# A change to a kernel

A Trainium2 kernel in raw Bass. Each change is traced through the code before it is run; then its result is given, and at the end why.

## The inputs

From the reference program:

~~~python
D_MODEL = 1024
BATCH = 1
SEQ = 512
DEPTH = 1
CONV_GROUPS = 8
ATTN_HEADS = 8
HEAD_DIM = D_MODEL // (CONV_GROUPS + ATTN_HEADS)
CONV_WIDTH = CONV_GROUPS * HEAD_DIM
ATTN_WIDTH = ATTN_HEADS * HEAD_DIM
MIX_WIDTH = CONV_WIDTH + ATTN_WIDTH
IN_WIDTH = 3 * CONV_WIDTH + 3 * ATTN_WIDTH
CONV_K = 3
MOBA_BLOCK = 256
MOBA_TOPK = 3
ATTN_Q_CHUNK = 64
PEER_HEADS = 8
PEER_NKEYS = 128
PEER_N_EXPERTS = PEER_NKEYS * PEER_NKEYS
PEER_DKEY = 256
PEER_TOPK = 16
PEER_TOKEN_CHUNK = 128
NORM_EPS = 1e-6
NEG_INF = -1e30
kernel_name = "hybrid_conv_moba_peer_block"
_drawn_inputs = setup_inputs
def setup_inputs(seed: int = 0) -> dict:
    key = jax.random.key(seed)
    ks = jax.random.split(key, 16)
    D = D_MODEL
    def nrm(k, shape, scale):
        return jax.random.normal(k, shape, jnp.float32) * scale
    return {
        "x": nrm(ks[0], (BATCH, SEQ, D), 1.0),
        "c": nrm(ks[1], (BATCH, D), 1.0),
        "ada_w": nrm(ks[2], (DEPTH, D, 6 * D), 0.5 * D ** -0.5),
        "ada_b": nrm(ks[3], (DEPTH, 6 * D), 0.02),
        "mix_pre_gain": 1.0 + nrm(ks[4], (DEPTH, D), 0.02),
        "mix_post_gain": 1.0 + nrm(ks[5], (DEPTH, D), 0.02),
        "w_in": nrm(ks[6], (DEPTH, D, IN_WIDTH), D ** -0.5),
        "conv_w": nrm(ks[7], (DEPTH, CONV_K, CONV_WIDTH), CONV_K ** -0.5),
        "group_gain": 1.0 + nrm(ks[8], (DEPTH, MIX_WIDTH), 0.02),
        "w_out": nrm(ks[9], (DEPTH, MIX_WIDTH, D), MIX_WIDTH ** -0.5),
        "ffn_pre_gain": 1.0 + nrm(ks[10], (DEPTH, D), 0.02),
        "ffn_post_gain": 1.0 + nrm(ks[11], (DEPTH, D), 0.02),
        "peer_wq": nrm(ks[12], (DEPTH, D, PEER_HEADS * PEER_DKEY), D ** -0.5),
        "peer_keys": nrm(ks[13], (DEPTH, PEER_HEADS, 2, PEER_NKEYS, PEER_DKEY // 2), (PEER_DKEY // 2) ** -0.5),
        "peer_u": nrm(ks[14], (DEPTH, PEER_N_EXPERTS, D), D ** -0.5),
        "peer_v": nrm(ks[15], (DEPTH, PEER_N_EXPERTS, D), D ** -0.5),
    }
def setup_inputs(seed=0):
    import zlib
    import numpy as np
    out = dict(_drawn_inputs(seed))
    spreads = {}
    factors = {}
    for name, (base, spread) in spreads.items():
        noise = np.random.default_rng([zlib.crc32(name.encode()), seed]).standard_normal(out[name].shape)
        drawn = base * np.exp(spread * noise) if base else spread * noise
        out[name] = __import__('jax').numpy.asarray(drawn.astype(out[name].dtype))
    for name, factor in factors.items():
        out[name] = (out[name] * factor).astype(out[name].dtype)
    return out
~~~

## The kernel

This version passes the check below. Parts that the changes do not touch are left out, as marked.

~~~python
from contextlib import ExitStack
import numpy as np
import concourse.bass as bass
from concourse import mybir
from concourse.alu_op_type import AluOpType as ALU
ACT = mybir.ActivationFunctionType
F32 = mybir.dt.float32
F16 = mybir.dt.float16
BF16 = mybir.dt.bfloat16
U32 = mybir.dt.uint32
AX = mybir.AxisListType
P = 128
D = 1024
T = 512
KC = D // P
TT = T // P
HD = 64
NCONV = 4
NHEAD = 8
PH = 8
NK = 128
K16 = 16
NE = NK
EPS = 1e-6
NEG = -1e30
LOG_EXP_TABLES = 6
W_SCALE = 256.0
G_SCALE = 64.0
UNSCALE = 1.0 / W_SCALE
Y_UNSCALE = 1.0 / (W_SCALE * G_SCALE)
PG1, PG1P, PGG, PG2, PG2P, PB, PCW = 0, 8, 16, 24, 32, 40, 88
NPAR = 88 + 3 * NCONV
SH1, SC1, GT1, SH2, SC2, GT2 = (8 * j for j in range(6))
WIN_ORDER = list(range(12, 24)) + [t for j in range(NCONV) for t in (4 + j, 8 + j, j)]
NORM_ORDER = (0, 4, 1, 5, 2, 6, 7, 3)
SUM_STEP = (10, 12, 19, 21, 28, 29, 37, 38)
STEPS = SUM_STEP[-1] + 4
PAIRS = [("ada", 2 * j) for j in range(8)]
# ... lines 39 to 45 left out
STAT_MIX = 2 * KC
STAT2 = 2 * KC + 1
SLOTS = 4
RING = 4
SPLIT0 = {"win": 0, "wout": 24, "wq": 32, "u": 48, "v": 48 + NE}
PAIR_AT = {p: n for n, p in enumerate(PAIRS)}
ADA_SEEN = {}
# ... lines 53 to 57 left out
UNITS = TT * PH
GTOK = 8
GCH = T // GTOK
G0 = UNITS + 8
GBLK = 64
NV_S0 = SPLIT0["v"]
class Chain:
    def __init__(self, eng, sem):
        self.eng, self.sem, self.base, self.n = eng, sem, 0, 0
    def mark(self, ins):
        self.n += 1
        ins.then_inc(self.sem, 1)
        return self.n
    def settle(self, n=None):
        self.eng.wait_ge(self.sem, self.base + (self.n if n is None else n))
    def link(self, ins):
        self.mark(ins)
        self.settle()
    def enter(self, it, steps):
        self.start, self.base, self.n = self.n, it * steps + self.n, 0
    def leave(self, steps, times):
        assert self.n == steps, (self.n, steps)
        self.base, self.n = 0, self.start + steps * times
def build(nc, xT, c_row, par, ada, win, wout, wq, keys, u, v, out):
    a_dram = nc.dram_tensor("act_spill", (NE, P, T), F32, kind="Internal").ap()
    g_dram = nc.dram_tensor("gate_spill", (T // GBLK, P, NK, GBLK), F32, kind="Internal").ap()
    with ExitStack() as ctx:
        def sb(name, shape, dt=F32):
            return ctx.enter_context(nc.sbuf_tensor(name, shape, dt))
        def sem(name):
            return ctx.enter_context(nc.semaphore(name))
        bank = [ctx.enter_context(nc.psum_tensor(f"bank{b}", [P, 512], F32)) for b in range(8)]
# ... lines 90 to 95 left out
        y_sb = sb("y_sb", [P, KC, T])
        big = sb("big", [P, 16384])
        par_sb = sb("par_sb", [P, NPAR])
# ... lines 99 to 116 left out
        def carve(at, shape):
            n = int(np.prod(shape))
            v_ = big[:, at:at + n]
            names = " ".join(f"a{j}" for j in range(len(shape)))
            if len(shape) > 1:
                v_ = v_.rearrange(f"p ({names}) -> p {names}", **{f"a{j}": s for j, s in enumerate(shape)})
            return v_, at + n
        x_rstd, _ = carve(0, (KC, T))
        mix_out, _ = carve(0, (KC, T))
# ... lines 126 to 130 left out
        gcT, at = carve(at, (2, T))
        conv_in, at = carve(at, (4, T + 2))
        probs, at = carve(at, (2, T))
        probsT, at = carve(at, (2, T))
# ... lines 135 to 146 left out
        assert at <= 16384
        y16 = y_sb[:, :, :].rearrange("p a b -> p (a b)").bitcast(F16).rearrange("p (a b) -> p a b", a=KC)
        y_hi, y_lo = y16[:, :, 0:T], y16[:, :, T:2 * T]
        negmax = sb("negmax", [P, 2])
# ... lines 151 to 162 left out
        onehot16 = sb("onehot16", [P, 2, 2, 256])
        sel_i = y_sb[:, 6:8, :]
        sel_v = sb("sel_v", [P, UNITS * K16])
        sel_sum = sb("sel_sum", [P, UNITS])
# ... lines 167 to 169 left out
        scal = sb("scal", [P, 2, 4, GTOK])
        oh = y_sb[:, :, :].rearrange("p a b -> p (a b)").bitcast(F16)
        oh_b = oh[:, 0:2048].rearrange("p (r t n) -> p r t n", r=2, t=GTOK)
        oh_h = oh[:, 2048:4096].rearrange("p (r t n) -> p r t n", r=2, t=GTOK)
# ... lines 174 to 179 left out
        s_hi = sem("hi_ready")
        s_lo = sem("lo_ready")
        s_tile = sem("tile_done")
        s_evac = [sem(f"tile_evacuated{j}") for j in range(2)]
        s_c = sem("c_in")
        s_silu = sem("silu_ready")
# ... lines 186 to 188 left out
        s_stat = sem("squares_summed")
        s_sqd = sem("square_to_add_ready")
        s_sqadd = sem("squares_added")
        s_gsum = sem("group_sum_copied")
# ... lines 193 to 242 left out
        PRIMED = 1
        TWO_FREE = 2
        block = ctx.enter_context(nc.Block())
        def apart(eng):
            eng.sem_inc(s_apart, 1)
        def landed(eng, kind, i):
            p = PAIR_AT[(kind, i - i % 2)]
            eng.wait_ge(s_stage[p % SLOTS], 16 * (p // SLOTS + 1))
            return stage[:, p % SLOTS, i % 2, :]
        def landed8(eng, pair0, it, j):
            eng.wait_ge(s_stage[j // 2 % SLOTS], it * 16 + 16 * (pair0 // SLOTS + j // 8 + 1))
            return stage[:, j // 2 % SLOTS, j % 2, :]
        @block.sync
        def _(sp):
            sp.dma_start(par_sb[:, :], par).then_inc(s_par, 16)
            sp.dma_start(silu_c, c_row.to_broadcast([P, D])).then_inc(s_c, 16)
            sp.dma_start(x_sb[:, :, :], xT).then_inc(s_x, 16)
            src = {"ada": ada, "win": win, "wout": wout}
            def load_pair(slot, chunks):
                sp.dma_start(stage[:, slot, :, :], chunks.rearrange("n p f -> p n f")).then_inc(s_stage[slot], 16)
            def freed(p):
                kind, i = PAIRS[p]
                if kind == "ada":
                    sp.wait_ge(s_ada, ADA_SEEN[p])
                else:
                    sp.wait_ge(s_lo, SPLIT0[kind] + i + 2)
# ... lines 269 to 276 left out
            def load_next(w, row, s0, s):
                sp.wait_ge(s_lo, s0 + 2 * s + 2)
                load_pair(s, w[bass.ds(row + 2 * s, 2)])
# ... lines 280 to 283 left out
            def spill_a(c, j):
                sp.wait_ge(s_gelu, c + 1)
                sp.dma_start(a_dram[bass.ds(c, 1)].rearrange("n p t -> p (n t)"),
                             a_out[:, j, :]).then_inc(s_aout[j], 16)
            def group(it, after, row):
                for half in range(2):
                    for s in (2 * half, 2 * half + 1):
                        load_next(after, row, it * 8 + SPLIT0["u"], s)
                    for j in range(4):
                        spill_a(it * 8 + 4 * half + j, j)
            def store_gates(blk, b):
                for r in range(2):
                    sp.wait_ge(s_gev[r], blk * 8 + 8 + PRIMED)
                sp.dma_start(g_dram[bass.ds(blk, 1)].rearrange("n p i t -> p (n i t)"),
                             gate_buf[:, b, :, :].rearrange("p i t -> p (i t)")).then_inc(s_gout[b], 16)
# ... lines 299 to 306 left out
            def load_ag(c, j):
                sp.dma_start(a_in[:, j, :], a_dram[bass.ds(c, 1)].rearrange("n p t -> p (n t)")
                             ).then_inc(s_agin[j], 16)
                sp.dma_start(g_in[:, j, :].rearrange("p (b t) -> p b t", b=T // GBLK),
                             g_dram[:, :, bass.ds(c, 1), :].rearrange("b p i t -> p b (i t)")
                             ).then_inc(s_agin[j], 16)
            def v_group(it, last):
                for half in range(2):
                    if not last:
                        for s in (2 * half, 2 * half + 1):
                            load_next(v, it * 8 + 8, it * 8 + SPLIT0["v"], s)
                    if not (last and half):
                        for j in range(4):
                            sp.wait_ge(s_w32, it * 8 + 4 * half + j + 1)
                            load_ag(it * 8 + 4 * half + 4 + j, j)
# ... lines 322 to 337 left out
        def _(pool):
# ... lines 339 to 353 left out
            ch.link(pool.iota(iota16[:, :], pattern=[[1, K16]], base=0, channel_multiplier=0,
                              allow_small_or_imprecise_dtypes=True))
            pool.memset(conv_in[:, :, 0:2], 0.0).then_inc(s_const, 1)
            pool.wait_ge(s_x, 16)
            pool.wait_ge(s_rstd, 1)
            for kc in range(KC):
                pool.tensor_tensor(out=x_rstd[:, kc, :], in0=x_sb[:, kc, :], in1=rstd[:, 0, :], op=ALU.mult
                                   ).then_inc(s_xr, 1)
            for m, y in enumerate(NORM_ORDER):
                if y < NCONV:
                    i = 12 + 3 * y + 2
                    pool.wait_ge(s_evac[i % 2], i // 2 + 1)
                else:
                    pool.wait_ge(s_ya, y - NCONV + 1)
                pool.wait_ge(s_stat, KC + m - 1)
                pool.tensor_tensor(out=sq[:, m % 2, :], in0=y_sb[:, y, :], in1=y_sb[:, y, :], op=ALU.mult
                                   ).then_inc(s_sq, 1)
            for kc in range(1, KC, 2):
                pool.wait_ge(s_res, kc + 1)
                pool.tensor_tensor(out=x_sb[:, kc, :], in0=x_sb[:, kc, :], in1=tmp[:, 1, :], op=ALU.add
                                   ).then_inc(s_x1[1], 1)
            pool.sem_inc(s_seli, TWO_FREE)
            key_rows = all_i[:, :, :, :].rearrange("p t h k -> p (t h) k")
            steps = 2 * 4
            with pool.Fori(0, UNITS // 2) as it:
                ch.enter(it, steps)
                for r in range(2):
                    pool.wait_ge(s_rank, it * 2 + r + 1)
                    hot = onehot16[:, r, :, :].rearrange("p h (k a) -> p h k a", k=K16)
                    ch.link(pool.tensor_tensor(
                        out=hot, in0=hot,
                        in1=key_rows[:, bass.ds(it * 4 + 2 * r, 2), :].unsqueeze(2).to_broadcast([P, 2, K16, K16]),
                        op=ALU.mult))
                    for w in (8, 4, 2):
                        ch.link(pool.tensor_tensor(out=hot[:, :, :, 0:w], in0=hot[:, :, :, 0:w],
                                                   in1=hot[:, :, :, w:2 * w], op=ALU.add))
                    pool.tensor_tensor(out=sel_i[:, :, bass.ds(it * (2 * K16) + K16 * r, K16)].unsqueeze(3),
                                       in0=hot[:, :, :, 0:1], in1=hot[:, :, :, 1:2], op=ALU.add
                                       ).then_inc(s_seli, 1)
            ch.leave(steps, UNITS // 2)
            pool.wait_ge(s_idx, 1)
            with pool.Fori(0, GCH // 2) as it:
                for r in range(2):
# ... lines 397 to 402 left out
                    for t in range(GTOK):
                        ins = pool.tensor_scalar(oh_b[:, r, t, :], iota_f[:, :], scal[:, r, 1, t:t + 1], None,
                                                 ALU.is_equal)
                    ins.then_inc(s_ohb, 1)
            for kc in range(1, KC, 2):
                pool.wait_ge(s_fres, kc + 1)
                pool.tensor_tensor(out=y_f[:, kc, :], in0=x_sb[:, kc, :], in1=tmp[:, 1, :], op=ALU.add
                                   ).then_inc(s_fin2[1], 1)
        @block.scalar
        def _(act):
            ch = Chain(act, s_act)
            def hi(s, piece):
                act.activation(w_hi[:, s % RING, :, :].rearrange("p a b -> p (a b)"), piece, ACT.Copy,
                               scale=W_SCALE).then_inc(s_hi, 1)
            def hi_at(s):
                if s < SPLIT0["wq"]:
                    kind = "win" if s < SPLIT0["wout"] else "wout"
                    piece = landed(act, kind, s - SPLIT0[kind])
                else:
                    piece = landed8(act, WQ_PAIR0, 0, s - SPLIT0["wq"])
                if s >= RING:
                    act.wait_ge(s_tile, s - RING + 1)
                hi(s, piece)
            def log_exp_tables():
                act.add_instruction(mybir.InstLoadActFuncSet(
                    name=nc.get_next_instruction_name(), engine=mybir.EngineType.Activation, ins=[], outs=[],
                    act_func_set_id=LOG_EXP_TABLES))
            def square(m, src, scale=1.0):
                if m >= 2:
                    act.wait_ge(s_stat, m - 1)
                return act.activation(sq[:, m % 2, :], src, ACT.Square, scale=scale)
            def square_to_add(norm, i, src, scale=1.0):
                if i >= 2:
                    act.wait_ge(s_sqadd, (KC - 2) * norm + max(1, i - 2))
                elif norm == 0:
                    act.wait_ge(s_stat, 2 * KC)
                return act.activation(sq[:, i % 2, :], src, ACT.Square, scale=scale)
            def inverse_root(r, m, src, width):
                act.wait_ge(s_stat, m + 1)
                if r:
                    act.wait_ge(s_rused, r - 1)
                act.activation(rstd[:, r % 2, :], src, ACT.Ln, bias=eps_sb[:, :],
                               scale=1.0 / width).then_inc(s_log, 1)
                act.wait_ge(s_log, r + 1)
                act.activation(rstd[:, r % 2, :], rstd[:, r % 2, :], ACT.Exp, scale=-0.5).then_inc(s_rstd, 1)
            for r in range(2):
                act.sem_inc(s_gev[r], PRIMED)
            act.wait_ge(s_c, 16)
            act.activation(silu_c, silu_c, ACT.Silu).then_inc(s_silu, 1)
# ... lines 452 to 460 left out
            for kc in range(KC):
                act.wait_ge(s_xr, kc + 1)
                act.activation(act_hi[:, kc, :], x_rstd[:, kc, :], ACT.Identity, bias=mod[:, SH1 + kc:SH1 + kc + 1],
                               scale=amul[:, 0, kc:kc + 1]).then_inc(s_acthi, 1)
                if kc in (3, 6):
                    hi_at(2 + kc // 6)
            for i in range(12):
                act.wait_ge(s_tile, i + 1)
                src = bank[i % 2][:, :]
                if i < 4:
                    ins = act.activation(qT[:, i, :], src, ACT.Copy, scale=UNSCALE * HD ** -0.5)
                elif i < 8:
                    ins = act.activation(kT[:, i - 4, :], src, ACT.Copy, scale=UNSCALE)
                else:
                    if i >= 10:
                        act.wait_ge(s_vtr, i - 9)
                    ins = act.activation(vT[:, i % 2, :], src, ACT.Copy, scale=UNSCALE)
                ins.then_inc(s_evac[i % 2], 1)
                hi_at(i + RING)
            for k in range(STEPS):
                if k >= 11 and (k - 11) % 8 == 0 and k < 36:
                    pair = (k - 11) // 8
                    act.wait_ge(s_pv, 8 * pair + 8)
                    act.activation(y_sb[:, NCONV + pair, :], bank[6][:, :], ACT.Copy).then_inc(s_ya, 1)
                if 2 <= k <= UNITS + 1:
                    n, b = k - 2, k % 2
                    w = P * (n % TT + 1)
                    act.wait_ge(s_ptr, n + 1)
                    if n >= 2:
                        act.wait_ge(s_pv, n - 1)
                    act.activation(probsT[:, b, 0:w], bank[4 + b][:, 0:w], ACT.Copy).then_inc(s_pT, 1)
                if k < UNITS:
                    n, b = k, k % 2
                    w = P * (n % TT + 1)
                    act.wait_ge(s_nmax, n + 1)
                    if n >= 2:
                        act.wait_ge(s_ptr, n - 1)
                    act.activation(probs[:, b, 0:w], bank[2 + b][:, 0:w], ACT.Exp, bias=negmax[:, b:b + 1],
                                   accum_out=psum_row[:, b:b + 1]).then_inc(s_exp, 1)
                if k % 3 == 2 and k < 36:
                    i = 12 + k // 3
                    if i % 3 == 0:
                        act.wait_ge(s_tile, i + 1)
                        if i >= 18:
                            act.wait_ge(s_evac[(i - 5) % 2], (i - 5) // 2 + 1)
                        act.activation(gcT[:, i // 3 % 2, :], bank[i % 2][:, :], ACT.Copy,
                                       scale=UNSCALE).then_inc(s_evac[i % 2], 1)
                    hi_at(i + RING)
                for m in range(KC):
                    if k == SUM_STEP[m]:
                        act.wait_ge(s_stat, KC + m + 1)
                        act.wait_ge(s_rused, m // 2 + 1)
                        act.activation(rstd[:, m % 2, :], bank[7][:, :], ACT.Copy).then_inc(s_gsum, 1)
                        if m % 2:
                            act.wait_ge(s_gsum, m + 1)
                            act.activation(rstd[:, :, :], rstd[:, :, :], ACT.Ln, bias=eps_sb[:, :], scale=1.0 / HD
                                           ).then_inc(s_log, 1)
                            act.wait_ge(s_log, m // 2 + 2)
                            act.activation(rstd[:, :, :], rstd[:, :, :], ACT.Exp, scale=-0.5).then_inc(s_rstd, 1)
                    if m % 2 and k == SUM_STEP[m] + 2:
                        for n in (m - 1, m):
                            act.wait_ge(s_act32, n + 1)
                            act.activation(y_hi[:, NORM_ORDER[n], :], tmp[:, n % 2, :], ACT.Copy
                                           ).then_inc(s_acthi, 1)
            for i in range(KC):
                act.wait_ge(s_tile, 24 + i + 1)
                act.activation(mix_out[:, i, :], bank[i % 2][:, :], ACT.Copy, scale=UNSCALE)
                square_to_add(0, i, bank[i % 2][:, :], UNSCALE).then_inc(s_evac[i % 2], 1)
                act.wait_ge(s_evac[i % 2], (24 + i) // 2 + 1)
                act.sem_inc(s_sqd, 1)
                hi_at(24 + i + RING)
            inverse_root(5, STAT_MIX, bank[5][:, :], D)
            for kc in range(KC):
                act.wait_ge(s_x1[kc % 2], kc // 2 + 1)
                square(STAT2 + kc, x_sb[:, kc, :]).then_inc(s_sq, 1)
            inverse_root(6, STAT2 + KC - 1, bank[6][:, :], D)
            for kc in range(KC):
                act.wait_ge(s_act32, KC + kc + 1)
                act.activation(act_hi[:, kc, :], tmp[:, kc % 2, :], ACT.Identity,
                               bias=mod[:, SH2 + kc:SH2 + kc + 1]).then_inc(s_acthi, 1)
            with act.Fori(0, 2) as it:
                for j in range(8):
                    act.wait_ge(s_tile, it * 8 + 32 + j + 1)
                    act.wait_ge(s_ps[j % 2], it * 4 + j // 2 + PRIMED)
                    act.activation(pq[:, j % 2, :], bank[j % 2][:, :], ACT.Copy, scale=UNSCALE
                                   ).then_inc(s_evac[j % 2], 1)
                    hi(32 + j + RING, landed8(act, WQ_PAIR0, it, j + RING))
            def gelu(c, it, j, first=False):
                act.wait_ge(s_tile, c + SPLIT0["u"] + 1)
                if not (first and j < 4):
                    act.wait_ge(s_aout[j % 4], it * 32 + 16 * (j // 4))
                act.activation(a_out[:, j % 4, :], bank[j % 2][:, :], ACT.Gelu_apprx_tanh,
                               scale=UNSCALE).then_inc(s_gelu, 1)
                hi(j, landed8(act, U_PAIR0, it, j + RING))
            for j in range(8):
                gelu(j, 0, j, first=True)
            with act.Fori(1, UNITS // 8) as it:
                for j in range(8):
                    gelu(it * 8 + j, it, j)
            for j in range(8):
                gelu(UNITS + j, UNITS // 8, j)
                if j == 1:
                    act.wait_ge(s_selv, 1)
                    act.activation(sel_v[:, :], sel_v[:, :], ACT.Exp).then_inc(s_selexp, 1)
            def gate_buffers(it, first):
                for b in range(2):
                    if not first:
                        act.wait_ge(s_gout[b], it * 16)
                    for j in range(8):
                        gelu(it * 16 + (G0 + 8 * b + j), it * 2 + (G0 // 8 + b), j)
                        for q in range(2):
                            act.wait_ge(s_gb[j % 2], it * 16 + 8 * b + 2 * (j // 2) + q + 1 + PRIMED)
                            act.activation(gate_buf[:, b, :, GTOK * j + 4 * q:GTOK * j + 4 * q + 4],
                                           bank[2 + 2 * (j % 2) + q][:, :].rearrange("p (t i) -> p i t", t=4),
                                           ACT.Copy).then_inc(s_gev[j % 2], 1)
            gate_buffers(0, True)
            with act.Fori(1, T // GBLK // 2) as it:
# ... lines 578 to 581 left out
            def w_high(c, j):
                act.wait_ge(s_w32, c + 1)
                act.activation(wgt_hi[:, j % 4, :], wgt[:, j % 2, :], ACT.Copy).then_inc(s_whi, 1)
            for j in range(8):
                gelu(NE - 8 + j, NE // 8 - 1, j)
# ... lines 587 to 589 left out
            def v_group(it, last):
                for j in range(8):
                    if not (last and j >= 6):
                        if j < 2:
                            act.wait_ge(s_tile, it * 8 + SPLIT0["v"] + j - 1)
                        w_high(it * 8 + j + 2, j + 2)
                    if not (last and j >= 4):
                        piece = landed8(act, V_PAIR0, it, j + RING)
                        act.wait_ge(s_tile, it * 8 + SPLIT0["v"] + j + 1)
                        hi(j, piece)
# ... lines 600 to 603 left out
            for kc in range(KC):
                act.wait_ge(s_ysum, kc + 1)
                square_to_add(1, kc, y_first[:, :] if kc == 0 else bank[kc][:, :],
                              1.0 if kc == 0 else Y_UNSCALE).then_inc(s_sqd, 1)
            inverse_root(7, STAT2 + KC, bank[0][:, :], D)
        @block.vector
        def _(dve):
            ch = Chain(dve, s_dve)
            def lo(s, ring, piece):
                dve.wait_ge(s_hi, s + 1)
                dve.scalar_tensor_tensor(out=w_lo[:, ring, :, :].rearrange("p a b -> p (a b)"), in0=piece,
                                         scalar=W_SCALE, in1=w_hi[:, ring, :, :].rearrange("p a b -> p (a b)"),
                                         op0=ALU.mult, op1=ALU.subtract).then_inc(s_lo, 1)
            def add_square(norm, i):
                if i == 0:
                    return
                dve.wait_ge(s_sqd, KC * norm + i + 1)
                if i > 1:
                    dve.wait_ge(s_sqadd, (KC - 2) * norm + i - 1)
                dve.tensor_tensor(sq_sum, sq[:, 0, :] if i == 1 else sq_sum, sq[:, i % 2, :], ALU.add
                                  ).then_inc(s_sq if i == KC - 1 else s_sqadd, 1)
            def lo_at(s):
                if s < SPLIT0["wq"]:
                    kind = "win" if s < SPLIT0["wout"] else "wout"
                    piece = landed(dve, kind, s - SPLIT0[kind])
                else:
                    piece = landed8(dve, WQ_PAIR0, 0, s - SPLIT0["wq"])
                lo(s, s % RING, piece)
            def ada_column(i):
                w = landed(dve, "ada", i)
                dve.tensor_tensor_reduce(out=w, in0=w, in1=silu_c, scale=1.0, scalar=0.0, op0=ALU.mult,
                                         op1=ALU.add, accum_out=mod[:, i:i + 1]).then_inc(s_ada, 1)
            for r in range(2):
                dve.sem_inc(s_psr[r], TWO_FREE)
                dve.sem_inc(s_oha[r], PRIMED)
            dve.wait_ge(s_par, 16)
            dve.wait_ge(s_silu, 1)
            for i in range(16):
                ada_column(i)
            dve.wait_ge(s_ada, 16)
            ch.link(dve.tensor_tensor(mod[:, 0:16], mod[:, 0:16], par_sb[:, PB:PB + 16], ALU.add))
            dve.scalar_tensor_tensor(out=amul[:, 0, :], in0=mod[:, SC1:SC1 + 8], scalar=1.0,
                                     in1=par_sb[:, PG1:PG1 + 8], op0=ALU.add, op1=ALU.mult).then_inc(s_mod, 1)
            dve.wait_ge(s_mod, 1)
            for kc in range(KC):
# ... lines 649 to 651 left out
                ch.link(dve.tensor_scalar(tmp[:, kc % 2, :], x_rstd[:, kc, :], amul[:, 0, kc:kc + 1],
                                          mod[:, SH1 + kc:SH1 + kc + 1], ALU.mult, ALU.add))
                dve.wait_ge(s_acthi, kc + 1)
                dve.tensor_tensor(act_lo[:, kc, :], tmp[:, kc % 2, :], act_hi[:, kc, :], ALU.subtract
                                  ).then_inc(s_actlo, 1)
            dve.sem_inc(s_rused, 1)
            for s in range(RING):
                lo_at(s)
            ada_column(16)
            ada_column(17)
            for i in range(12):
                lo_at(i + RING)
                if i % 2:
                    ada_column(16 + i + 1)
                    ada_column(16 + i + 2)
                if i >= 9:
                    dve.wait_ge(s_vtr, i - 8)
                    dve.tensor_copy(v_tok[:, :, P * (i - 9):P * (i - 8)],
                                    bank[4 + (i - 9) % 2][:, :].rearrange("p (a b) -> p a b", a=TT)
                                    ).then_inc(s_vtok, 1)
            dve.wait_ge(s_vtr, 4)
            dve.tensor_copy(v_tok[:, :, 3 * P:4 * P], bank[5][:, :].rearrange("p (a b) -> p a b", a=TT)
                            ).then_inc(s_vtok, 1)
            dve.wait_ge(s_const, 1)
            for k in range(STEPS):
                if 1 <= k <= UNITS:
                    n, b = k - 1, (k - 1) % 2
                    w = P * (n % TT + 1)
                    dve.wait_ge(s_exp, n + 1)
                    if n >= 2:
                        dve.wait_ge(s_norm, n - 1)
                    ch.link(dve.reciprocal(rrow[:, b:b + 1], psum_row[:, b:b + 1]))
                    dve.tensor_scalar(probs[:, b, 0:w], probs[:, b, 0:w], rrow[:, b:b + 1], None, ALU.mult
                                      ).then_inc(s_norm, 1)
                if k < UNITS:
                    n, b = k, k % 2
                    w = P * (n % TT + 1)
                    dve.wait_ge(s_score, n + 1)
                    if n >= 2:
                        dve.wait_ge(s_exp, n - 1)
                    dve.tensor_reduce(negmax[:, b:b + 1], bank[2 + b][:, 0:w], AX.X, ALU.max,
                                      negate=True).then_inc(s_nmax, 1)
                if k % 3 == 2 and k < 36:
                    i = 12 + k // 3
                    src = bank[i % 2][:, :]
                    j = (i - 12) // 3
                    if i % 3 == 1:
                        dve.wait_ge(s_tile, i + 1)
                        dve.wait_ge(s_evac[(i - 1) % 2], (i - 1) // 2 + 1)
                        dve.scalar_tensor_tensor(out=conv_in[:, j, 2:T + 2], in0=src, scalar=UNSCALE,
                                                 in1=gcT[:, (i - 1) // 3 % 2, :], op0=ALU.mult, op1=ALU.mult
                                                 ).then_inc(s_evac[i % 2], 1)
                        dve.wait_ge(s_evac[i % 2], i // 2 + 1)
                        tap = [par_sb[:, PCW + 3 * j + t:PCW + 3 * j + t + 1] for t in range(3)]
                        ch.link(dve.tensor_scalar(y_sb[:, j, :], conv_in[:, j, 0:T], tap[0], None, ALU.mult))
                        for t in (1, 2):
                            ch.link(dve.scalar_tensor_tensor(out=y_sb[:, j, :], in0=conv_in[:, j, t:T + t],
                                                             scalar=tap[t], in1=y_sb[:, j, :],
                                                             op0=ALU.mult, op1=ALU.add))
                    if i % 3 == 2:
                        dve.wait_ge(s_tile, i + 1)
                        dve.scalar_tensor_tensor(out=y_sb[:, j, :], in0=src, scalar=UNSCALE, in1=y_sb[:, j, :],
                                                 op0=ALU.mult, op1=ALU.mult).then_inc(s_evac[i % 2], 1)
                    lo_at(i + RING)
                for m in range(1, KC, 2):
                    if k == SUM_STEP[m] + 1:
                        dve.wait_ge(s_rstd, m // 2 + 2)
                        for n in (m - 1, m):
                            y = NORM_ORDER[n]
                            if n >= 2:
                                dve.wait_ge(s_actlo, KC + n - 1)
                            dve.scalar_tensor_tensor(out=tmp[:, n % 2, :], in0=y_sb[:, y, :],
                                                     scalar=par_sb[:, PGG + y:PGG + y + 1], in1=rstd[:, n % 2, :],
                                                     op0=ALU.mult, op1=ALU.mult).then_inc(s_act32, 1)
                    if k == SUM_STEP[m] + 3:
                        for n in (m - 1, m):
                            y = NORM_ORDER[n]
                            dve.wait_ge(s_acthi, KC + n + 1)
                            dve.tensor_tensor(y_lo[:, y, :], tmp[:, n % 2, :], y_hi[:, y, :], ALU.subtract
                                              ).then_inc(s_actlo, 1)
                        dve.sem_inc(s_rused, 1)
                if k % 6 == 5 and k < 36:
                    i = 12 + k // 3
                    ada_column(16 + i + 1)
                    ada_column(16 + i + 2)
            for i in range(KC):
                add_square(0, i)
                lo_at(24 + i + RING)
                if i % 2 and i < 7:
                    ada_column(40 + i + 1)
                    ada_column(40 + i + 2)
                if i == 5:
                    dve.wait_ge(s_ada, 48)
                    ch.link(dve.tensor_tensor(mod[:, 16:48], mod[:, 16:48], par_sb[:, PB + 16:PB + 48], ALU.add))
                    dve.tensor_tensor(gmul[:, 0, :], mod[:, GT1:GT1 + 8], par_sb[:, PG1P:PG1P + 8], ALU.mult)
                    ch.link(dve.tensor_tensor(gmul[:, 1, :], mod[:, GT2:GT2 + 8], par_sb[:, PG2P:PG2P + 8], ALU.mult))
                    dve.tensor_scalar(gmul[:, 1, :], gmul[:, 1, :], Y_UNSCALE, None, ALU.mult)
                    ch.link(dve.scalar_tensor_tensor(out=amul[:, 1, :], in0=mod[:, SC2:SC2 + 8], scalar=1.0,
                                                     in1=par_sb[:, PG2:PG2 + 8], op0=ALU.add, op1=ALU.mult))
            dve.wait_ge(s_rstd, 6)
            dve.wait_ge(s_actlo, 2 * KC)
            for kc in range(KC):
                if kc >= 2:
                    dve.wait_ge(s_x1[kc % 2], kc // 2)
                dve.scalar_tensor_tensor(out=tmp[:, kc % 2, :], in0=mix_out[:, kc, :],
                                         scalar=gmul[:, 0, kc:kc + 1], in1=rstd[:, 1, :],
                                         op0=ALU.mult, op1=ALU.mult).then_inc(s_res, 1)
                if kc % 2 == 0:
                    dve.wait_ge(s_res, kc + 1)
                    dve.tensor_tensor(x_sb[:, kc, :], x_sb[:, kc, :], tmp[:, 0, :], ALU.add).then_inc(s_x1[0], 1)
            dve.wait_ge(s_res, KC)
            dve.sem_inc(s_rused, 1)
            dve.wait_ge(s_x1[0], KC // 2)
            dve.wait_ge(s_x1[1], KC // 2)
            dve.wait_ge(s_rstd, 7)
            for kc in range(KC + 1):
                if kc < KC:
                    if kc >= 2:
                        dve.wait_ge(s_actlo, 2 * KC + kc - 1)
                    dve.scalar_tensor_tensor(out=tmp[:, kc % 2, :], in0=x_sb[:, kc, :], scalar=amul[:, 1, kc:kc + 1],
                                             in1=rstd[:, 0, :], op0=ALU.mult, op1=ALU.mult).then_inc(s_act32, 1)
                if kc:
                    dve.wait_ge(s_acthi, 2 * KC + kc)
                    dve.scalar_tensor_tensor(out=act_lo[:, kc - 1, :], in0=tmp[:, (kc - 1) % 2, :],
                                             scalar=mod[:, SH2 + kc - 1:SH2 + kc], in1=act_hi[:, kc - 1, :],
                                             op0=ALU.add, op1=ALU.subtract).then_inc(s_actlo, 1)
            dve.wait_ge(s_act32, 2 * KC)
            dve.sem_inc(s_rused, 1)
            def top16(groups, vals, idx, srcs, works, after_max=None, before_last=None):
                def step(put, seen=None):
                    marks = []
                    for g, qs in enumerate(groups):
                        if seen is not None:
                            ch.settle(seen[g])
                        apart(dve)
                        for q in qs:
                            ins = put(q)
                        marks.append(ch.mark(ins))
                    return marks
                seen = step(lambda q: dve.max(vals[q][:, 0:8], srcs[q]))
                if after_max is not None:
                    after_max()
                seen = step(lambda q: dve.max_index(idx[q][:, 0:8], vals[q][:, 0:8], srcs[q]), seen)
                seen = step(lambda q: dve.match_replace(out=works[q], in_to_replace=vals[q][:, 0:8],
                                                        in_values=srcs[q], imm_value=-3.0e38))
                seen = step(lambda q: dve.max(vals[q][:, 8:16], works[q]), seen)
                if before_last is not None:
                    before_last()
                step(lambda q: dve.max_index(idx[q][:, 8:16], vals[q][:, 8:16], works[q]), seen)
            steps = 8 * (5 * 2 + 1)
            with dve.Fori(0, 2) as it:
                ch.enter(it, steps)
                def keep(j):
                    ch.settle()
                    dve.tensor_copy(all_v[:, :, bass.ds(it * 8 + j, 1), :].rearrange("p t h k -> p t (h k)"),
                                    top_v[:, j % 2, :, :])
                    ch.mark(dve.tensor_copy(
                        all_i[:, :, bass.ds(it * 8 + j, 1), :].rearrange("p t h k -> p t (h k)"),
                        top_i[:, j % 2, :, :]))
                for j in range(8):
# ... lines 812 to 814 left out
                    top16(((0, 1), (2, 3)), [top_v[:, r, q, :] for q in range(TT)],
                          [top_i[:, r, q, :] for q in range(TT)],
                          [src[:, NK * q:NK * q + NK] for q in range(TT)], [work1[:, q, :] for q in range(TT)],
                          after_max=(lambda: keep(j - 1)) if j else None,
                          before_last=lambda: lo(it * 8 + 32 + j + RING, j % RING,
                                                 landed8(dve, WQ_PAIR0, it, j + RING)))
                    dve.sem_inc(s_psr[r], 1)
                keep(7)
                ch.settle()
            ch.leave(steps, 2)
            rows = all_v[:, :, :, :].rearrange("p t h k -> p (t h) k")
            def u_lo(it, j):
                lo(it * 8 + SPLIT0["u"] + j + RING, j % RING, landed8(dve, U_PAIR0, it, j + RING))
            def unit(it, j):
                r = j % 2
                ch.link(dve.tensor_tensor(
                    cand[:, :].rearrange("p (a b) -> p a b", a=K16),
                    rows[:, bass.ds(it * 16 + 2 * j, 1), :].rearrange("p a k -> p k a").to_broadcast([P, K16, K16]),
                    rows[:, bass.ds(it * 16 + 2 * j + 1, 1), :].to_broadcast([P, K16, K16]), ALU.add))
                top16(((0,),), [best_v], [best_p], [cand[:, :]], [cand2[:, :]],
                      before_last=(lambda: u_lo(it, j - 1)) if j else None)
                ch.settle()
                dve.tensor_copy(sel_v[:, bass.ds(it * 128 + K16 * j, K16)], best_v[:, :])
                dve.tensor_scalar(rank[:, r, 0, :], best_p[:, :], 4, None, ALU.logical_shift_right)
                ch.link(dve.tensor_scalar(rank[:, r, 1, :], best_p[:, :], 15, None, ALU.bitwise_and))
                dve.wait_ge(s_seli, it * 8 + j - 1 + TWO_FREE)
                dve.tensor_tensor(onehot16[:, r, :, :].rearrange("p h (k a) -> p (h k) a", a=K16),
# ... lines 842 to 857 left out
            for j in range(8):
                if j == 2:
                    dve.wait_ge(s_selexp, 1)
                    ch.link(dve.tensor_reduce(sel_sum[:, :], sv, AX.X, ALU.add))
                    ch.link(dve.reciprocal(sel_sum[:, :], sel_sum[:, :]))
                    dve.scalar_tensor_tensor(out=sv, in0=sv, scalar=G_SCALE,
                                             in1=sel_sum[:, :].unsqueeze(2).to_broadcast([P, UNITS, K16]),
                                             op0=ALU.mult, op1=ALU.mult).then_inc(s_gate, 1)
                if j < 7:
                    u_lo(g, j)
# ... lines 868 to 875 left out
            with dve.Fori(0, GCH // 8) as it:
                for j in range(8):
# ... lines 878 to 880 left out
                    for t in range(GTOK):
                        for q, rows_ in ((2, oh_h), (3, oh_l)):
                            ins = dve.tensor_scalar(rows_[:, r, t, :], iota_f[:, :], scal[:, r, 0, t:t + 1],
                                                    scal[:, r, q, t:t + 1], ALU.is_equal, ALU.mult)
                    ins.then_inc(s_oha[r], 1)
                    lo(it * 8 + SPLIT0["u"] + G0 + j - 1 + RING, (j - 1) % RING,
# ... lines 887 to 891 left out
            def weigh(c, it, j):
                dve.wait_ge(s_agin[j % 4], it * 64 + 32 * (j // 4 + 1))
                if j >= 2:
                    dve.wait_ge(s_wlo, c - 1)
                dve.tensor_tensor(wgt[:, j % 2, :], a_in[:, j % 4, :], g_in[:, j % 4, :], ALU.mult
                                  ).then_inc(s_w32, 1)
                dve.wait_ge(s_whi, c + 1)
                dve.tensor_tensor(wgt_lo[:, j % 4, :], wgt[:, j % 2, :], wgt_hi[:, j % 4, :], ALU.subtract
                                  ).then_inc(s_wlo, 1)
            def v_group(it, last):
                for j in range(8):
                    if not (last and j >= 6):
                        weigh(it * 8 + j + 2, it, j + 2)
                    if not (last and j >= 4):
                        lo(it * 8 + SPLIT0["v"] + j + RING, j % RING, landed8(dve, V_PAIR0, it, j + RING))
            for j in range(8):
# ... lines 908 to 913 left out
            dve.wait_ge(s_ysum, 1)
            dve.tensor_scalar(y_first, bank[0][:, :], Y_UNSCALE, None, ALU.mult).then_inc(s_fin0, 1)
            for kc in range(KC):
                add_square(1, kc)
            dve.wait_ge(s_rstd, 8)
            for kc in range(KC):
                if kc >= 2:
                    dve.wait_ge(s_fin2[kc % 2], kc // 2)
                if kc == 0:
                    ch.link(dve.tensor_scalar(gmul[:, 0, 0:1], gmul[:, 1, 0:1], 1.0 / Y_UNSCALE, None, ALU.mult))
                dve.scalar_tensor_tensor(out=tmp[:, kc % 2, :], in0=y_first if kc == 0 else bank[kc][:, :],
                                         scalar=gmul[:, 0, 0:1] if kc == 0 else gmul[:, 1, kc:kc + 1],
                                         in1=rstd[:, 1, :], op0=ALU.mult, op1=ALU.mult).then_inc(s_fres, 1)
                if kc % 2 == 0:
                    dve.wait_ge(s_fres, kc + 1)
                    dve.tensor_tensor(y_f[:, kc, :], x_sb[:, kc, :], tmp[:, 0, :], ALU.add).then_inc(s_fin2[0], 1)
        @block.tensor
        def _(pe):
            def stat(m, kc, n, lhs, dst):
                pe.wait_ge(s_sq, m + 1)
                pe.matmul(dst[:, :], lhs[:, :], sq[:, m % 2, :], start=(kc == 0), stop=(kc == n - 1)
                          ).then_inc(s_stat, 1)
            def stat_sum(m, dst):
                pe.wait_ge(s_sq, m + 1)
                pe.matmul(dst[:, :], ones[:, :], sq_sum, start=True, stop=True).then_inc(s_stat, 1)
            def part(s, ring, p, dst, rhs=(act_hi, act_lo), order=range(KC)):
                if p == 0:
                    pe.wait_ge(s_hi, s + 1)
                if p == 2:
                    pe.wait_ge(s_lo, s + 1)
                w = w_lo if p == 2 else w_hi
                a = rhs[p == 1]
                for n, kc in enumerate(order):
                    ins = pe.matmul(dst[:, :], w[:, ring, kc, :], a[:, kc, :], start=(p == 0 and n == 0),
                                    stop=(p == 2 and n == KC - 1))
                if p == 2:
                    ins.then_inc(s_tile, 1)
            def tile(s, ring, dst, **more):
                for p in range(3):
                    part(s, ring, p, dst, **more)
            def tile_at(s, **more):
                pe.wait_ge(s_evac[s % 2], s // 2)
                tile(s, s % RING, bank[s % 2], **more)
            def first_two(s, ready, rhs=(act_hi, act_lo), order=range(KC), early=0):
                dst = [bank[s % 2], bank[(s + 1) % 2]]
                for i in range(2):
                    if s:
                        pe.wait_ge(s_evac[(s + i) % 2], (s + i) // 2)
                    pe.wait_ge(s_hi, s + i + 1)
                def low(which):
                    for i in range(2):
                        pe.wait_ge(s_lo, s + i + 1)
                        for kc in which:
                            ins = pe.matmul(dst[i][:, :], w_lo[:, (s + i) % RING, kc, :], rhs[0][:, kc, :],
                                            start=False, stop=(kc == order[-1]))
                        if which[-1] == order[-1]:
                            ins.then_inc(s_tile, 1)
                for n, kc in enumerate(order):
                    for p, there in enumerate((s_acthi, s_actlo)):
                        pe.wait_ge(there, ready + n + 1)
                        for i in range(2):
                            pe.matmul(dst[i][:, :], w_hi[:, (s + i) % RING, kc, :], rhs[p][:, kc, :],
                                      start=(p == 0 and n == 0), stop=False)
                    if n == early - 1:
                        low(order[:early])
                low(order[early:])
            for r in range(2):
                pe.sem_inc(s_ps[r], PRIMED)
                pe.sem_inc(s_gb[r], PRIMED)
            pe.wait_ge(s_const, 1)
            for kc in range(KC):
                stat(kc, kc, KC, ones, bank[6])
            def v_transpose(j):
                pe.wait_ge(s_evac[j % 2], 4 + j // 2 + 1)
                if j >= 2:
                    pe.wait_ge(s_vtok, j - 1)
                for kt in range(TT):
                    ins = pe.transpose(bank[4 + j % 2][:, P * kt:P * kt + P], vT[:, j % 2, P * kt:P * kt + P],
                                       ident[:, :])
                ins.then_inc(s_vtr, 1)
# ... lines 994 to 998 left out
            def scores(n):
                h, qt, b = 2 * (n // 8) + n % 8 // 4, n % 4, n % 2
                r0 = HD * (h % 2)
                if n >= 2:
                    pe.wait_ge(s_exp, n - 1)
                dst = bank[2 + b]
                pe.matmul(dst[:, 0:P * (qt + 1)], qT[r0:r0 + HD, h // 2, P * qt:P * qt + P],
                          kT[r0:r0 + HD, h // 2, 0:P * (qt + 1)], start=True, stop=False)
                pe.matmul(dst[:, P * qt:P * qt + P], ident_bf[:, :], mask_bf[:, :], start=False, stop=True
                          ).then_inc(s_score, 1)
            def transposes(n):
                qt, b = n % 4, n % 2
                pe.wait_ge(s_norm, n + 1)
                if n >= 2:
                    pe.wait_ge(s_pT, n - 1)
                for kt in range(qt + 1):
                    ins = pe.transpose(bank[4 + b][:, P * kt:P * kt + P], probs[:, b, P * kt:P * kt + P],
                                       ident[:, :])
                ins.then_inc(s_ptr, 1)
            def values(n):
                h, qt, b = 2 * (n // 8) + n % 8 // 4, n % 4, n % 2
                r0 = HD * (h % 2)
                pe.wait_ge(s_pT, n + 1)
                if n % 8 == 0 and n:
                    pe.wait_ge(s_ya, n // 8)
                for kt in range(qt + 1):
                    ins = pe.matmul(bank[6][r0:r0 + HD, P * qt:P * qt + P], v_tok[:, kt, HD * h:HD * h + HD],
                                    probsT[:, b, P * kt:P * kt + P], start=(kt == 0), stop=(kt == qt))
                ins.then_inc(s_pv, 1)
            for k in range(STEPS):
                i = 12 + k // 3
                if k < 36:
                    if k % 3 == 0:
                        pe.wait_ge(s_evac[i % 2], i // 2)
                    part(i, i % RING, k % 3, bank[i % 2])
                if k == 0:
# ... lines 1035 to 1055 left out
            def peer_scores(it, j):
                pe.wait_ge(s_evac[j % 2], it * 4 + 16 + j // 2 + 1)
                pe.wait_ge(s_psr[j % 2], it * 4 + j // 2 - 1 + TWO_FREE)
                for tt in range(TT):
                    ins = pe.matmul(bank[2 + j % 4][:, NK * tt:NK * tt + NK], pq[:, j % 2, P * tt:P * tt + P],
                                    keys_sb[:, bass.ds(it * 8 + j, 1), :].rearrange("p a n -> p (a n)"),
                                    start=True, stop=True)
                ins.then_inc(s_ps[j % 2], 1)
            def peer_tile(it, j):
                pe.wait_ge(s_evac[j % 2], it * 4 + 16 + j // 2)
                tile(it * 8 + 32 + j, j % RING, bank[j % 2])
                if j:
                    peer_scores(it, j - 1)
# ... lines 1069 to 1077 left out
            for b in range(2):
                pe.wait_ge(s_evac[b], 24)
            def expert_tile(it, j):
                if j >= 2:
                    pe.wait_ge(s_gelu, it * 8 + j - 1)
                else:
                    pe.wait_ge(s_hi, it * 8 + SPLIT0["u"] + j + 3)
                tile(it * 8 + SPLIT0["u"] + j, j % RING, bank[j % 2])
# ... lines 1086 to 1122 left out
            def v_ready(it, j):
                pe.wait_ge(s_hi, it * 8 + SPLIT0["v"] + j + 1)
                pe.wait_ge(s_lo, it * 8 + SPLIT0["v"] + j + 1)
                pe.wait_ge(s_whi, it * 8 + j + 1)
                pe.wait_ge(s_wlo, it * 8 + j + 1)
            def v_bank(j, dt, first=False, last=False):
                for w, a in ((w_hi, wgt_hi), (w_hi, wgt_lo), (w_lo, wgt_hi)):
                    ins = pe.matmul(bank[dt][:, :], w[:, j % RING, dt, :], a[:, j % 4, :],
                                    start=(first and a is wgt_hi and w is w_hi), stop=(last and w is w_lo))
                return ins
            def v_tile(it, j):
                v_ready(it, j)
                for dt in range(KC):
                    ins = v_bank(j, dt)
                ins.then_inc(s_tile, 1)
# ... lines 1138 to 1157 left out
def tiles(w):
    k, n = w.shape
    return np.ascontiguousarray(w.reshape(k // P, P, n // P, P).transpose(2, 1, 0, 3)).reshape(n // P, P, k)
def columns(vec):
    return vec.reshape(-1, P).T
def kernel(**inputs):
# ... lines 1164 to 1183 left out
    args = [nc.dram_tensor(name, a.shape, mybir.dt.from_np(a.dtype), kind="ExternalInput").ap()
            for name, a in arrays.items()]
    out = nc.dram_tensor("outT", (P, KC, T), F32, kind="ExternalOutput").ap()
# ... lines 1187 to 1191 left out
~~~

## The check

Each version is built for the chip and then run in the instruction-level simulator with its race detector on. The run must end, and the outputs must be finite and agree with the reference within bounds. A version can fail by a data race, a semaphore race, a deadlock, NaN or inf, wrong values, a read of memory that it has not written, or a refusal by the build. The simulator fills memory that was never written with NaN and refuses most reads of bytes that still belong to an earlier tile.

## Change 1, to the kernel above

~~~diff
--- before.py
+++ after.py
@@ -524,10 +524,10 @@
                                            ).then_inc(s_acthi, 1)
             for i in range(KC):
                 act.wait_ge(s_tile, 24 + i + 1)
-                act.activation(mix_out[:, i, :], bank[i % 2][:, :], ACT.Copy, scale=UNSCALE)
-                square_to_add(0, i, bank[i % 2][:, :], UNSCALE).then_inc(s_evac[i % 2], 1)
-                act.wait_ge(s_evac[i % 2], (24 + i) // 2 + 1)
-                act.sem_inc(s_sqd, 1)
+                square_to_add(0, i, bank[i % 2][:, :], UNSCALE).then_inc(s_sqd, 1)
+                act.wait_ge(s_sqd, i + 1)
+                act.activation(mix_out[:, i, :], bank[i % 2][:, :], ACT.Copy, scale=UNSCALE
+                               ).then_inc(s_evac[i % 2], 1)
                 hi_at(24 + i + RING)
             inverse_root(5, STAT_MIX, bank[5][:, :], D)
             for kc in range(KC):
@@ -701,18 +701,22 @@
                         dve.scalar_tensor_tensor(out=conv_in[:, j, 2:T + 2], in0=src, scalar=UNSCALE,
                                                  in1=gcT[:, (i - 1) // 3 % 2, :], op0=ALU.mult, op1=ALU.mult
                                                  ).then_inc(s_evac[i % 2], 1)
-                        dve.wait_ge(s_evac[i % 2], i // 2 + 1)
-                        tap = [par_sb[:, PCW + 3 * j + t:PCW + 3 * j + t + 1] for t in range(3)]
-                        ch.link(dve.tensor_scalar(y_sb[:, j, :], conv_in[:, j, 0:T], tap[0], None, ALU.mult))
-                        for t in (1, 2):
-                            ch.link(dve.scalar_tensor_tensor(out=y_sb[:, j, :], in0=conv_in[:, j, t:T + t],
-                                                             scalar=tap[t], in1=y_sb[:, j, :],
-                                                             op0=ALU.mult, op1=ALU.add))
                     if i % 3 == 2:
                         dve.wait_ge(s_tile, i + 1)
                         dve.scalar_tensor_tensor(out=y_sb[:, j, :], in0=src, scalar=UNSCALE, in1=y_sb[:, j, :],
                                                  op0=ALU.mult, op1=ALU.mult).then_inc(s_evac[i % 2], 1)
                     lo_at(i + RING)
+                if k < 36 and k % 9 in (6, 7):
+                    j = k // 9
+                    i = 12 + 3 * j + 1
+                    tap = [par_sb[:, PCW + 3 * j + t:PCW + 3 * j + t + 1] for t in range(3)]
+                    if k % 9 == 6:
+                        dve.wait_ge(s_evac[i % 2], i // 2 + 1)
+                        ch.link(dve.tensor_scalar(y_sb[:, j, :], conv_in[:, j, 0:T], tap[0], None, ALU.mult))
+                    t = k % 9 - 5
+                    ch.link(dve.scalar_tensor_tensor(out=y_sb[:, j, :], in0=conv_in[:, j, t:T + t],
+                                                     scalar=tap[t], in1=y_sb[:, j, :],
+                                                     op0=ALU.mult, op1=ALU.add))
                 for m in range(1, KC, 2):
                     if k == SUM_STEP[m] + 1:
                         dve.wait_ge(s_rstd, m // 2 + 2)
@@ -730,10 +734,8 @@
                             dve.tensor_tensor(y_lo[:, y, :], tmp[:, n % 2, :], y_hi[:, y, :], ALU.subtract
                                               ).then_inc(s_actlo, 1)
                         dve.sem_inc(s_rused, 1)
-                if k % 6 == 5 and k < 36:
-                    i = 12 + k // 3
-                    ada_column(16 + i + 1)
-                    ada_column(16 + i + 2)
+                if k >= 6 and k % 6 < 2 and k < 38:
+                    ada_column(16 + 12 + 2 * (k // 6) + k % 6)
             for i in range(KC):
                 add_square(0, i)
                 lo_at(24 + i + RING)
~~~

### Trace

1. Diff in order.
   - ACT, mix loop: the square now comes first and increments `s_sqd` itself. ACT waits `s_sqd` at i+1, then the Copy into `mix_out` increments `s_evac[i % 2]`. The old wait on `s_evac` and the `sem_inc(s_sqd, 1)` are gone. Touches `sq`, `mix_out`, banks 0 and 1.
   - DVE, `i % 3 == 1`: the `s_evac` wait and the three tap instructions leave.
   - DVE, new block at `k % 9 in (6, 7)`: the same wait and taps on `conv_in`, `y_sb[:, j]`, `par_sb`, chain `s_dve`.
   - DVE, ada columns: from pairs at `k % 6 == 5` to single columns at `k % 6 < 2`, 6 <= k < 38. Touches `stage`, `mod`, `s_ada`.

2. Mix loop, counts. Norm 0 gives `s_sqd` one increment per i, so eight. `add_square` waits `KC * norm + i + 1`: i = 1 needs 2, i = 7 needs 8, and norm 1 starts at 10, with i = 1. The norm-1 squares still use `.then_inc(s_sqd, 1)`. The new ACT wait at i+1 is met only by ACT's own increments, since nothing printed but these squares increments it. `s_evac[i % 2]` gets one increment per i, as before: tile 24 brings `s_evac[0]` to 13, tile 31 brings `s_evac[1]` to 16.

3. Can PE overwrite a bank while one of the two reads is under way? PE takes tile 26 after `s_evac[0]` reaches 13, which the Copy of i = 0 gives. Before that Copy is issued, `act.wait_ge(s_sqd, i + 1)` has seen the square complete. Both reads are finished at the increment. The two ACT reads of the bank are on one engine, so no bank collision comes from them.

4. Is `sq` safe with the square moved ahead? Trip 0 waits `s_stat` 16. Trips 2 and 3 wait `s_sqadd` 1, after DVE's add 1 has read both halves. Trip 4 waits 2, after add 2 read half 0; trip 7 waits 5, after add 5 read half 1. DVE reads half i%2 only after `s_sqd` i+1, now raised by the square's own completion. Closed.

5. Does the Copy, now behind the `s_sqadd` wait, create a cycle? At i = 2 ACT needs add 1. DVE reaches it after `lo_at(28)`, whose `s_hi` comes from ACT's `hi_at(28)` in trip 0, and add 1 needs `s_sqd` 2, from trip 1. At i = 4 ACT needs add 2, behind `lo_at(29)` and ada columns 42 and 43. `hi_at(29)` is issued in trip 1, and the columns need only their load. Nothing there waits for the Copy of trip 4. At i = 7 add 5 is needed, behind `lo_at(32)`, whose high half ACT issued in trip 4. No cycle.

6. Who orders the last `mix_out` write before DVE reads it? DVE waits `s_rstd` 6, from the Exp of `inverse_root(5, ...)`, later on ACT. The Trainium skill's PSUM page calls the ScalarE queue strict FIFO and says an increment attached to an engine instruction fires at its completion. The skill warns that same-engine dependencies through memory need a semaphore; here there is a further link. `inverse_root` waits `s_stat` 17, and its Exp waits `s_log` 6, so the Copy of trip 7 is several ACT instructions older than the Exp whose increment DVE sees, and `hi_at(35)` lies between. The old form likewise had an unmarked Copy before a marked square, so this assumption is not a new one. FIFO service of the ACT queue closes it.

7. Operand check. Copy reads fp32 PSUM with an immediate scale and writes fp32 SBUF; the square is unchanged. The DVE tap instructions have the same operands as the removed ones.

8. Taps, indices. First trips: k = 6 gives j = 0, i = 13, t = 1 after tap 0; k = 7 gives t = 2. Middle: k = 24 and 25 give j = 2, i = 19. Last: k = 33 and 34 give j = 3, i = 22. `conv_in[:, j, 2:T + 2]` is written at k = 5, 14, 23, 32, one step ahead each time. The gate multiply reads `y_sb[:, j, :]` at k = 8, 17, 26, 35, one step after the last tap. Each j gets taps 0, 1 and 2 in order.

9. Read after write. For j = 0 the wait is `s_evac[1] >= 7`, which tile 13's `scalar_tensor_tensor` raises. Could a later increment meet it early? Tile 15 raises `s_evac[1]` to 8, but PE waits for 7 before writing that tile, so order is fixed. For j = 1 the wait is `s_evac[0] >= 9`, by tile 16; j = 3 waits for 12, by tile 22. Every tap is a `ch.link`, which settles, so each reads a finished predecessor and the k = 8 gate does too. `conv_in` columns 0:2 are covered by `dve.wait_ge(s_const, 1)` as before.

10. Other users of row j of `y_sb`. Pool squares row 0 after tile 14's evacuation, which the gate raises; that gate is in place. The `y_lo` writes at k = 15, 24, 32 and 41 touch rows 0 and 4, 1 and 5, 2 and 6, 7 and 3. At k = 15 the taps write row 1, at k = 24 row 2. The fp16 view keeps each row's bytes within that row, so no overlap. `gcT` slots: ACT's tile 18 waits for tile 13's evacuation, raised by the instruction that reads `gcT`, which has not moved.

11. The removed wait stood between the `conv_in` write and `lo_at(17)`. `lo` waits for `s_hi` 18 and writes `w_lo` slot 1; `hi_at(17)` waits `s_tile` 14, so tile 13 has finished with that slot. Independent of the removed wait.

12. Chain count: three links per j, four values of j, 12 in all before and after. Each link settles on its own number, and `enter` takes its base from the same total.

13. Ada columns. Old: k = 5 gave 30, 31; k = 11 gave 32, 33; k = 35 gave 40, 41. New: k = 6 gives 28+2 = 30, k = 7 gives 31; k = 12 gives 32; k = 36 gives 28+12 = 40 and k = 37 gives 41. The mix loop continues with 42. All 48 occur once, in order, so `s_ada` still reaches 48 and its intermediate counts still denote the same columns.

14. Can the later release of a `stage` slot stop SP? The order against weight chunks on DVE is kept: `lo_at(17)` at k = 5, columns 30 and 31, `lo_at(18)` at k = 8. At the end `lo_at(27)` is at k = 35, columns 40 and 41 at 36 and 37, then `lo_at(28)`. ACT asks for chunk 18 at k = 8, after its part of k = 6 and 7, and the columns at k = 6 need from ACT only step-6 or earlier results. Chunk 28 is asked for after ACT's step loop, and ACT's late steps need DVE results that sit behind columns 40 and 41 only; those need a slot freed by a pair four places earlier. The order of `PAIRS` and `ADA_SEEN` is left out, but an unchanged DVE consumption order with ACT's next request later than the columns leaves no cycle in the printed lines.

15. Weighing. No fault was found on any hunk. The riskiest new access is the tap at k = 6, 15, 24, 33 reading `conv_in` a step after its write, closed by `dve.wait_ge(s_evac[i % 2], i // 2 + 1)`; next is the bank read by the Copy, closed by its own `s_evac` increment. The remaining doubt is the hidden pair schedule. The forecast is that the version passes.

Verdict before the run: it passes the check (chance of passing: 92 in 100).

### Result

The version passed the check.

## Why change 1 passed

A near version failed with a data race:

~~~text
PsumBankConflict: PSUM bank conflict (core 0): PE WRITE(bank0) and the earlier Activation READ(bank0) both use PSUM bank 0, partitions 0-31, and nothing orders them: the earlier instruction is Activation instruction #157 and engine PE is only synchronized with Activation instructions through #156.
Prior Instruction I-1487 : ACT Activation out=[dt.float32@big_set:[[16384, 128], [1, 512]]] in=[dt.float32@bank0_set:[[512, 128], [1, 512]], 0, 0.00390625, 0] func=ActivationFunctionType.Copy 
[cut]
~~~

From that version to this one:

~~~diff
--- before.py
+++ after.py
@@ -526,7 +526,7 @@
                 act.wait_ge(s_tile, 24 + i + 1)
                 square_to_add(0, i, bank[i % 2][:, :], UNSCALE).then_inc(s_sqd, 1)
-                act.activation(mix_out[:, i, :], bank[i % 2][:, :], ACT.Copy, scale=UNSCALE)
                 act.wait_ge(s_sqd, i + 1)
-                act.sem_inc(s_evac[i % 2], 1)
+                act.activation(mix_out[:, i, :], bank[i % 2][:, :], ACT.Copy, scale=UNSCALE
+                               ).then_inc(s_evac[i % 2], 1)
                 hi_at(24 + i + RING)
             inverse_root(5, STAT_MIX, bank[5][:, :], D)
~~~

The place most easily broken is the hand-back of banks 0 and 1 in ACT's mix loop. Two reads of `bank[i % 2]` must finish before PE writes tile 24 + i + 2 there.

Here the square increments `s_sqd`, ACT waits for `i + 1`, and only then issues the Copy, which carries `.then_inc(s_evac[i % 2], 1)`. For i = 0 that raises `s_evac[0]` to 13, the value PE awaits before tile 26, so both reads are finished.

The near version left the Copy unmarked, waited on `s_sqd` and then ran `sem_inc(s_evac[i % 2], 1)`. The wait proves the square only. The message says so: the reader is a `func=...Copy` on bank0, instruction #157, and PE is synchronized only through #156, likely the square issued just before.

The deciding rule builds on the PSUM page: a sequencer-side increment behind no wait or explicit drain that covers the engine instruction is not a completion signal for it, and here the increment belongs on the engine instruction. The message agrees.

In the original kernel the Copy was unmarked too, but the marked square came after it on ACT's FIFO queue, and the `s_evac` increment sat on that square.

The trace in hindsight. The forecast was right. Step 3 decided it: the increment of `s_evac` sits on the Copy, and the Copy is issued after the square has completed. Recounted: 13 for tile 24, 16 for tile 31, and 13 awaited by PE before tile 26. Step 14 rests on the left-out `PAIRS` order and `ADA_SEEN`; the pass settles that doubt for the simulator. Step 6 rests on ACT finishing its instructions in order; the PSUM page says only that the ScalarE queue is strict FIFO, so completion in order is an inference there, and the chip itself is not run.

To carry over. When two reads of a PSUM bank are reordered on ScalarE, check that the increment which frees the bank covers the last read issued: on that read itself, or behind a wait or explicit drain that covers it, and not on a `sem_inc` behind a wait that only the earlier read satisfies.
